# A change to a kernel

A Trainium2 kernel in Tile. Each change is traced through the code before it is run; then its result is given, and at the end why.

## The inputs

From the reference program:

~~~python
D_MODEL = 2048
BATCH = 1
SEQ = 256
DEPTH = 1
GRID_W = 64
CTX_LEN = 256
CONV_WIDTH = D_MODEL // 2
CONV_TAPS = 3
N_DIFF_HEADS = 8
DIFF_HEAD_DIM = 64
ATTN_WIDTH = N_DIFF_HEADS * 2 * DIFF_HEAD_DIM
ROPE_THETA = 10000.0
AXIS_ROT = DIFF_HEAD_DIM // 2
Q_BLOCK = 128
RMS_EPS = 1e-6
QK_SCALE = DIFF_HEAD_DIM ** -0.5
A_OFF = 0
Q_OFF = A_OFF + 4 * CONV_WIDTH
K_OFF = Q_OFF + ATTN_WIDTH
V_OFF = K_OFF + ATTN_WIDTH
ZB_OFF = V_OFF + ATTN_WIDTH
G_OFF = ZB_OFF + ATTN_WIDTH
PROJ_COLS = G_OFF + 2 * D_MODEL
kernel_name = "hybrid_shortconv_diffattn_dit_block"
_drawn_inputs = setup_inputs
def setup_inputs(seed: int = 0) -> dict:
    key = jax.random.key(seed)
    ks = jax.random.split(key, 14)
    f32 = jnp.float32
    x = jax.random.normal(ks[0], (BATCH, SEQ, D_MODEL), f32)
    c = jax.random.normal(ks[1], (BATCH, D_MODEL), f32)
    ctx = jax.random.normal(ks[2], (BATCH, CTX_LEN, D_MODEL), f32)
    c_ctx = jax.random.normal(ks[3], (D_MODEL,), f32)
    w_ada = jax.random.normal(ks[4], (DEPTH, D_MODEL, 3 * D_MODEL), f32) * (0.5 * D_MODEL ** -0.5)
    b_ada = jax.random.normal(ks[5], (DEPTH, 3 * D_MODEL), f32) * 0.01
    w_in = jax.random.normal(ks[6], (DEPTH, D_MODEL, PROJ_COLS), f32) * (D_MODEL ** -0.5)
    conv_w = jax.random.normal(ks[7], (DEPTH, CONV_TAPS, CONV_WIDTH), f32) * (CONV_TAPS ** -0.5)
    diff_lambda = jax.random.normal(ks[8], (DEPTH, 4, DIFF_HEAD_DIM), f32) * 0.1
    subln_w = 1.0 + 0.01 * jax.random.normal(ks[9], (DEPTH, 2 * DIFF_HEAD_DIM), f32)
    w_out_a = jax.random.normal(ks[10], (DEPTH, CONV_WIDTH, D_MODEL), f32) * (CONV_WIDTH ** -0.5)
    w_out_b = jax.random.normal(ks[11], (DEPTH, ATTN_WIDTH, D_MODEL), f32) * (ATTN_WIDTH ** -0.5)
    w_o = jax.random.normal(ks[12], (DEPTH, D_MODEL, D_MODEL), f32) * (D_MODEL ** -0.5)
    final_norm_w = 1.0 + 0.01 * jax.random.normal(ks[13], (D_MODEL,), f32)
    return {"x": x, "c": c, "ctx": ctx, "c_ctx": c_ctx, "w_ada": w_ada, "b_ada": b_ada,
            "w_in": w_in, "conv_w": conv_w, "diff_lambda": diff_lambda, "subln_w": subln_w,
            "w_out_a": w_out_a, "w_out_b": w_out_b, "w_o": w_o, "final_norm_w": final_norm_w}
def setup_inputs(seed=0):
    import zlib
    import numpy as np
    out = dict(_drawn_inputs(seed))
    spreads = {}
    factors = {'b_ada': 7.352, 'diff_lambda': 8.0, 'subln_w': 8.0, 'final_norm_w': 5.563}
    for name, (base, spread) in spreads.items():
        noise = np.random.default_rng([zlib.crc32(name.encode()), seed]).standard_normal(out[name].shape)
        drawn = base * np.exp(spread * noise) if base else spread * noise
        out[name] = __import__('jax').numpy.asarray(drawn.astype(out[name].dtype))
    for name, factor in factors.items():
        out[name] = (out[name] * factor).astype(out[name].dtype)
    return out
~~~

## The kernel

This version passes the check below.

~~~python
import math
from contextlib import ExitStack
import numpy as np
import concourse.bass as bass
import concourse.tile as tile
from concourse import mybir
from concourse._compat import with_exitstack
F32 = mybir.dt.float32
F32R = mybir.dt.float32r
BF16 = mybir.dt.bfloat16
AF = mybir.ActivationFunctionType
ALU = mybir.AluOpType
AX = mybir.AxisListType
P = 128
D = 2048
T = 256
KT = D // P
GROUPS = [(k, 1) for k in range(4)] + [(k, 2) for k in range(4, 16, 2)]
CONVW = 1024
NH = 8
HD = 64
A_XA, A_GB, A_GC, A_ZA = 0, 1024, 2048, 3072
Q_OFF, K_OFF, V_OFF, ZB_OFF, G_OFF = 4096, 5120, 6144, 7168, 8192
EPS = 1e-6
QK_SCALE = HD ** -0.5
LAM_INIT = 0.8 - 0.6 * math.exp(0.0)
C_ID, C_ONE, C_COS, C_SIN = 0, 128, 256, 512
C_ALL = 768
RAWB, ADAB, T1B = 6, 6, 3
AHEAD = 4
ATT0, ATTS = 4, 4
KEEP, LAG = 8, 3
WARM = 20
STAT = 2
GLAG = 4
SC = 3
FIRST = (0, 0, 5, 7)
def shape_constants():
    f = np.float32
    rows = T // 64
    row = np.repeat(np.arange(rows, dtype=f), 64)
    col = np.tile(np.arange(64, dtype=f), rows)
    inv = np.power(f(10000.0), -np.arange(0, 32, 2, dtype=f) / f(32)).astype(f)
    ar, ac = row[:, None] * inv, col[:, None] * inv
    ang = np.concatenate([ar, ar, ac, ac], axis=-1).astype(f)
    cos, sin = np.cos(ang).astype(f), np.sin(ang).astype(f)
    sign = np.where((np.arange(64) % 32) < 16, f(-1), f(1))
    k = np.zeros((P, C_ALL), f)
    k[:, C_COS:C_COS + T] = np.concatenate([cos.T, cos.T], 0)
    k[:, C_SIN:C_SIN + T] = np.concatenate([(sin * sign).T, (sin * sign).T], 0)
    k[:, C_ONE:C_ONE + P] = 1.0
    k[:, C_ID:C_ID + P] = np.eye(P, dtype=f)
    return k
@with_exitstack
def block_kernel(ctx: ExitStack, tc: tile.TileContext, x, c, cx, c_ctx, w_ada, b_ada, w_in, conv_w,
                 diff_lambda, subln_w, w_out_a, w_out_b, w_o, final_w, consts, out):
    nc = tc.nc
    V, A, G, E = nc.vector, nc.scalar, nc.gpsimd, nc.tensor
    one = ctx.enter_context(tc.tile_pool(name="one", bufs=1))
    wp = ctx.enter_context(tc.tile_pool(name="wp", bufs=4))
    sm = ctx.enter_context(tc.tile_pool(name="sm", bufs=2))
    early = ExitStack()
    p1 = early.enter_context(tc.tile_pool(name="p1", bufs=2))
    ps = ctx.enter_context(tc.tile_pool(name="ps", bufs=8, space=bass.MemoryType.PSUM))
    def bank(name):
        return ps.tile([P, 512], F32, tag="bank", name=name)
    specs, made = {}, {}
    def later(name, shape, tag, dtype=F32):
        specs[name] = (shape, dtype, tag)
        def get():
            if name not in made:
                made[name] = one.tile(shape, dtype, tag=tag, name=name)
            return made[name]
        return get
    plan = []
    def do(fn, *args):
        plan.append((None, lambda _, fn=fn, args=args: fn(*args)))
    def use(spec, fn):
        plan.append((spec, fn))
    def split(raw, hi, lo):
        A.copy(hi, raw)
        V.tensor_tensor(lo, raw, hi.bitcast(F32), op=ALU.subtract)
    def piece(w, k0, nk, c0, name, dst=None):
        return (w, k0, nk, c0, 512, name, True, dst)
    def rawpiece(w, k0, nk, c0, width, name, take=None):
        return (w, k0, nk, c0, width, name, False, take)
    room = {True: RAWB, False: ADAB}
    def run_plan():
        loads = [s for s, _ in plan if s is not None]
        kind = [s[6] or s[3] >= 2 * D for s in loads]
        queue = {t: [n for n in range(len(loads)) if kind[n] == t] for t in (True, False)}
        open_, raws, parts = {True: 0, False: 0}, {}, {}
        state = {"split": 0}
        def advance(done):
            while True:
                n = state["split"]
                if n in raws and n < done + AHEAD:
                    name, two, dst = loads[n][5:]
                    if two:
                        nk = loads[n][2]
                        hi, lo = dst() if dst else (wp.tile([P, nk, 512], F32R, tag="hi", name=f"hi_{name}"),
                                                    wp.tile([P, nk, 512], F32R, tag="lo", name=f"lo_{name}"))
                        split(raws.pop(n), hi, lo)
                        parts[n] = (hi, lo)
                        open_[True] -= 1
                    elif dst:
                        dst(raws.pop(n))
                        parts[n] = None
                        open_[kind[n]] -= 1
                    else:
                        parts[n] = raws.pop(n)
                    state["split"] += 1
                    continue
                ready = [q[0] for t, q in queue.items() if q and open_[t] < room[t]]
                if not ready:
                    return
                n = min(ready)
                w, k0, nk, c0, width, name = loads[n][:6]
                pool, tag = (wp, "raw") if kind[n] else (p1, "ada")
                raw = pool.tile([P, nk, width], F32, tag=tag, name=f"raw_{name}", bufs=RAWB if pool is wp else ADAB)
                nc.sync.dma_start(raw, w[k0 * P:(k0 + nk) * P, c0:c0 + width].rearrange("(k p) n -> p k n", p=P))
                raws[n] = raw
                queue[kind[n]].pop(0)
                open_[kind[n]] += 1
        n = 0
        for spec, fn in plan:
            if spec is None:
                fn(None)
            else:
                advance(n)
                fn(parts.pop(n))
                if not spec[6] and not spec[7]:
                    open_[kind[n]] -= 1
                n += 1
    cst = one.tile([P, C_COS], F32, name="cst")
    rot = one.tile([P, 2 * T], F32, tag="rot", name="rot")
    nc.scalar.dma_start(cst, consts[:, 0:C_COS])
    cosT, sinT = rot[:, 0:T], rot[:, T:2 * T]
    ones, ident = cst[:, C_ONE:C_ONE + P], cst[:, C_ID:C_ID + P]
    half = D // 2
    xins = {}
    def load_tokens(s, t):
        for n in range(2):
            if s == 0:
                if n == 0:
                    whole = one.tile([P, 2, half], F32, tag=f"vv{t}", name=f"xin{s}{t}")
                xin = whole[:, n]
            else:
                pool, tag, bufs = ((wp, "raw", RAWB), (wp, "raw", RAWB), (p1, "ada", ADAB), (p1, "hctx", 2))[t * 2 + n]
                xin = pool.tile([P, half], F32, tag=tag, name=f"xin{s}{t}{n}", bufs=bufs)
            nc.sync.dma_start(xin, (x, cx)[s][0, t * P:(t + 1) * P, n * half:(n + 1) * half])
            xins[s, t, n] = xin
    for t in range(2):
        load_tokens(0, t)
    H = one.tile([P, KT, 2, T], F32R, name="H")
    hc = {}
    NC, NV = 32, 73
    cv = one.tile([NC, P], F32, tag="kT0", name="cv")
    vec = one.tile([NV, P], F32, tag="kT1", name="vec")
    nc.scalar.dma_start(cv[0:16, :], c.rearrange("b (k p) -> (b k) p", p=P))
    nc.scalar.dma_start(cv[16:32, :], c_ctx.rearrange("(k p) -> k p", p=P))
    nc.scalar.dma_start(vec[0:48, :], b_ada.rearrange("b (k p) -> (b k) p", p=P))
    nc.scalar.dma_start(vec[48:72, :], conv_w.rearrange("b t (k p) -> (b t k) p", p=P))
    nc.scalar.dma_start(vec[72:73, :], subln_w)
    csg = one.tile([P, 32], F32, name="csg")
    nlam = one.tile([P, 1], F32, name="nlam")
    V.memset(nlam, 1.0)
    A.activation(csg[:, 0:1], nlam, AF.Sigmoid)
    ct = one.tile([P, NC], F32, name="ct")
    vt = one.tile([P, NV], F32, name="vt")
    bT, convT = vt[:, 0:48], vt[:, 48:72]
    subT = one.tile([P, 1], F32, name="subT")
    cT = one.tile([P, P], F32, name="cT")
    cond = cT[:, 0:2 * KT].rearrange("p (k s) -> p k s", s=2)
    G.memset(cT, 0.0)
    warm = bank("warm")
    for n in range(WARM):
        E.matmul(warm[:, 0:P], cT, cT, start=True, stop=True)
    def columns(dst, src, n):
        pt = bank("cols")
        E.transpose(pt[:, :n], src, ident[0:n, 0:n])
        V.tensor_copy(dst, pt[:, :n])
    def condition():
        columns(ct, cv, NC)
        A.activation(csg, ct, AF.Sigmoid)
        V.tensor_tensor(cond.rearrange("p k s -> p s k"), ct.rearrange("p (s k) -> p s k", s=2),
                        csg.rearrange("p (s k) -> p s k", s=2), op=ALU.mult)
        A.activation(nlam, csg[:, 0:1], AF.Sqrt)
    def vectors():
        columns(vt, vec, NV)
        V.tensor_scalar(subT, vt[:, 72:73], 1.0 - LAM_INIT, None, op0=ALU.mult)
    def load_late():
        nc.sync.dma_start(rot, consts[:, C_COS:C_ALL])
        dl = sm.tile([P, 4, HD], F32, tag="b2", name="dl")
        nc.sync.dma_start(dl, diff_lambda.rearrange("b f d -> b (f d)").broadcast_to([P, 4 * HD])
                          .rearrange("p (f d) -> p f d", d=HD))
        dl2 = dl.rearrange("p (a b) d -> p a b d", b=2)
        lam2 = sm.tile([P, 2], F32, tag="lam", name="lam2")
        V.tensor_tensor(dl2[:, :, 0, :], dl2[:, :, 0, :], dl2[:, :, 1, :], op=ALU.mult)
        V.tensor_reduce(lam2, dl2[:, :, 0, :], AX.X, ALU.add)
        A.activation(lam2, lam2, AF.Exp)
        V.tensor_tensor(nlam, lam2[:, 1:2], lam2[:, 0:1], op=ALU.subtract)
        V.tensor_scalar(nlam, nlam, -LAM_INIT, None, op0=ALU.add)
    def rstd_of(ssq, n, width, name, pool=sm):
        w = pool.tile([P, 4, width], F32, tag="rs", name=f"{name}_w")
        v, s, r, t = (w[:, i, :] for i in range(4))
        V.tensor_scalar(v, ssq, 1.0 / n, EPS, op0=ALU.mult, op1=ALU.add)
        A.activation(s, v, AF.Sqrt)
        V.reciprocal(r, s)
        V.tensor_tensor(t, r, r, op=ALU.mult)
        V.scalar_tensor_tensor(t, t, -0.5, v, op0=ALU.mult, op1=ALU.mult)
        V.scalar_tensor_tensor(r, t, 1.5, r, op0=ALU.add, op1=ALU.mult)
        return r
    XT = [one.tile([P, KT // 2, T], F32, tag=f"xt{n}", name=f"XT{n}") for n in range(4)]
    def xt(s, k, n):
        return XT[2 * s + k // 8][:, k % 8:k % 8 + n, :]
    def pair(name):
        return sm.tile([P, 2, T], F32, tag="t1", bufs=T1B, name=name)
    both_rows = pair("rstd")
    rows = [both_rows[:, s, :] for s in range(2)]
    stats = {}
    def transpose_tokens(s):
        ssq = sm.tile([P, 2, 2], F32, tag="ssq", name=f"ssq{s}")
        tot = sm.tile([P, 2], F32, tag="tot", name=f"tot{s}")
        for t in range(2):
            xin = [xins.pop((s, t, n)) for n in range(2)]
            junk = sm.tile([P, 2, half], BF16, tag="b4", name=f"junk{s}{t}")
            for n in range(2):
                V.scalar_tensor_tensor(junk[:, n], xin[n], 1.0, xin[n], op0=ALU.mult, op1=ALU.mult,
                                       accum_out=ssq[:, t, n:n + 1])
            for g in range(KT // 4):
                if (t, g) == (1, STAT):
                    V.tensor_tensor(tot, ssq[:, :, 0], ssq[:, :, 1], op=ALU.add)
                    r = rstd_of(tot, D, 2, f"r{s}")
                pt = bank(f"xt_{s}{t}{g}")
                for i in range(4):
                    E.transpose(pt[:, i * P:(i + 1) * P], xin[g // 2][:, (g % 2 * 4 + i) * P:(g % 2 * 4 + i + 1) * P],
                                ident)
                A.copy(xt(s, g * 4, 4)[:, :, t * P:(t + 1) * P], pt.rearrange("p (k q) -> p k q", q=P))
        diags = pair(f"diag{s}")
        diag = [diags[:, t, 0:P] for t in range(2)]
        for t in range(2):
            V.tensor_scalar(diag[t], ident, r[:, t:t + 1], None, op0=ALU.mult)
        stats[s] = diag
        if s:
            room.update({True: RAWB, False: ADAB})
    def spread_rows(s):
        pr = bank(f"rows{s}")
        for t in range(2):
            E.matmul(pr[:, t * P:(t + 1) * P], ones, stats[s][t], start=True, stop=True)
        A.copy(rows[s], pr[:, 0:T])
    def load_context():
        load_tokens(1, 0)
        load_tokens(1, 1)
    scT = one.tile([P, KT, 2], F32, name="scT")
    shT = one.tile([P, KT, 2], F32, name="shT")
    def ada_items(k0, nk, part):
        width = nk * P
        per = {1: 8, 2: 4, 3: 2, 4: 2}[nk]
        box = {}
        items = []
        def fn(kk):
            def f(raw):
                if kk == 0:
                    box["pa"] = bank(f"ada_{part}_{k0}")
                pa = box["pa"]
                for i in range(per):
                    k = kk + i
                    q = 32 * (k % 4)
                    E.matmul(pa[q:q + 32, 0:width], cT[:, 2 * k:2 * k + 32], raw[:, i, :], start=k < 4, stop=k >= KT - 4)
                if kk + per == KT:
                    box["row"] = sm.tile([P, width], F32, tag="b2", name=f"arow_{part}_{k0}")
                    A.copy(box["row"], pa[:, 0:width])
            return f
        def finish():
            row = box["row"]
            pt = bank(f"adat_{part}_{k0}")
            for i in range(nk):
                E.transpose(pt[:, i * P:(i + 1) * P], row[:, i * P:(i + 1) * P], ident)
            sums = sm.tile([P, nk, 2], F32, tag="adas", name=f"adas_{part}_{k0}")
            V.tensor_reduce(sums, pt[:, 0:width].rearrange("p (k j a) -> p k a j", j=4, a=32)[:, :, 0:2, :], AX.X, ALU.add)
            dst = (shT, scT)[part][:, k0:k0 + nk, :]
            b = bT[:, part * KT + k0:part * KT + k0 + nk].unsqueeze(2).broadcast_to([P, nk, 2])
            V.scalar_tensor_tensor(dst, sums, float(part), b, op0=ALU.add, op1=ALU.add)
        for kk in range(0, KT, per):
            items.append((rawpiece(w_ada[0], kk, per, part * D + k0 * P, width, f"ada{part}_{k0}_{kk}"), fn(kk)))
        return items, finish
    scaled = {}
    def modulate_scale(k0, nk, streams=(0, 1)):
        for s in streams:
            hf = scaled[k0, s] = sm.tile([P, nk, T], F32, tag="b4", name=f"hf{k0}{s}")
            for i in range(nk):
                V.scalar_tensor_tensor(hf[:, i, :], xt(s, k0 + i, 1)[:, 0, :], scT[:, k0 + i, s:s + 1], rows[s],
                                       op0=ALU.mult, op1=ALU.mult)
    def modulate_shift(k0, nk, streams=(0, 1)):
        for s in streams:
            hf, dst = scaled.pop((k0, s)), H[:, k0:k0 + nk]
            if s:
                dst = p1.tile([P, nk, 2, T], F32R, tag="hctx", name=f"hctx{k0}")
                hc.update({k0 + i: dst[:, i] for i in range(nk)})
            for i in range(nk):
                sh, hi, lo = shT[:, k0 + i, s:s + 1], dst[:, i, 0, :], dst[:, i, 1, :]
                A.activation(hi, hf[:, i, :], AF.Identity, bias=sh)
                V.scalar_tensor_tensor(lo, hf[:, i, :], sh, hi.bitcast(F32), op0=ALU.add, op1=ALU.subtract)
    kT = [later(f"kT{j}", [P, 4, 2, T], f"kT{j}") for j in range(2)]
    vv = [later(f"vv{j}", [P, 4, 512], f"vv{j}") for j in range(2)]
    def stream(s, k):
        return hc[k] if s else H[:, k]
    def cuts(k0, nk):
        return [(k, min(2, k0 + nk - k)) for k in range(k0, k0 + nk, 2)]
    def value_mms(pb, parts, i, b, k, first, last):
        hi, lo = parts
        ts = slice((b % 2) * P, (b % 2) * P + P)
        h = stream(b // 2, k)
        hh, hl = h[:, 0, ts], h[:, 1, ts]
        for n, (l, r) in enumerate(((hh, hi[:, i, :]), (hh, lo[:, i, :]), (hl, hi[:, i, :]))):
            E.matmul(pb, l, r, start=first and n == 0, stop=last and n == 2)
    def key_mms(pb, parts, i, ct, s, k, first, last):
        hi, lo = parts
        cs = slice(ct * P, (ct + 1) * P)
        h = stream(s, k)
        for n, (l, r) in enumerate(((hi, h[:, 0, :]), (hi, h[:, 1, :]), (lo, h[:, 0, :]))):
            E.matmul(pb[:, s * T:(s + 1) * T], l[:, i, cs], r, start=first and n == 0, stop=last and n == 2)
    def first_keys(parts, j, s):
        for ct in range(4):
            pb = bank(f"k_{j}{ct}{s}")
            key_mms(pb, parts, 0, ct, s, 0, True, True)
            A.copy(kT[j]()[:, ct, s, :], pb[:, s * T:(s + 1) * T])
    def first_values(parts, j, s):
        for b in (2 * s, 2 * s + 1):
            pb = bank(f"v_{j}{b}")
            value_mms(pb, parts, 0, b, 0, True, True)
            A.copy(vv[j]()[:, b, :], pb)
    def key_steps(k0, nk, j):
        box, held, last = {}, [], k0 + nk
        def step(kk, per, s, ct):
            parts = held[(kk - k0) // 2]
            if (s, kk) == (0, k0):
                box[ct] = bank(f"k{k0}_{j}{ct}")
            for i in range(per):
                key_mms(box[ct], parts, i, ct, s, kk + i, kk + i == k0, kk + i == last - 1)
            if s and kk + per == last:
                dst = kT[j]()[:, ct].rearrange("p s t -> p (s t)")
                V.tensor_tensor(dst, box[ct], dst, op=ALU.add)
        out = []
        for kk, per in cuts(k0, nk):
            out.append((piece(w_in[0], kk, per, K_OFF + j * 512, f"k{j}_{kk}"), held.append))
            out += [(None, lambda _, a=(kk, per, 0, ct): step(*a)) for ct in range(4)]
        for ct in range(4):
            out += [(None, lambda _, a=(kk, per, 1, ct): step(*a)) for kk, per in cuts(k0, nk)]
        return out
    def value_steps(k0, nk, j):
        box, held = {}, []
        def step(kk, per, b):
            if kk == k0:
                box[b] = bank(f"v{k0}_{j}{b}")
            for i in range(per):
                value_mms(box[b], held[-1], i, b, kk + i, kk + i == k0, kk + i == k0 + nk - 1)
            if kk + per == k0 + nk:
                dst = vv[j]()[:, b, :]
                V.tensor_tensor(dst, box[b], dst, op=ALU.add)
        out = []
        for kk, per in cuts(k0, nk):
            out.append((piece(w_in[0], kk, per, V_OFF + j * 512, f"v{j}_{kk}"), held.append))
            out += [(None, lambda _, a=(kk, per, b): step(*a)) for b in range(4)]
        return out
    def project_items(w, c0, nk, mov, evac, name):
        box = {}
        def fn(kk):
            def f(parts):
                hi, lo = parts
                for q in range(2):
                    if kk == 0:
                        box[q] = bank(f"{name}_{q}")
                    for c in range(2):
                        out, cs = box[q][:, c * T:(c + 1) * T], slice((2 * q + c) * P, (2 * q + c + 1) * P)
                        for i in range(2):
                            m = mov(kk + i)
                            for n, (l, r) in enumerate(((hi, m[:, 0, :]), (hi, m[:, 1, :]), (lo, m[:, 0, :]))):
                                E.matmul(out, l[:, i, cs], r, start=c + kk + i + n == 0,
                                         stop=c == 1 and kk + i == nk - 1 and n == 2)
                    if kk + 2 == nk:
                        evac(q, box[q].rearrange("p (c t) -> p c t", c=2))
            return f
        return [(piece(w, kk, 2, c0, f"{name}_{kk}"), fn(kk)) for kk in range(0, nk, 2)]
    def h_lat(k):
        return H[:, k]
    def rope(dst, t, name):
        n = t.shape[1]
        cos, sin = (r.unsqueeze(1).broadcast_to([P, n, T]) for r in (cosT, sinT))
        sh = pair(f"rope_{name}")[:, 0:n, :]
        V.stream_shuffle(sh, t, [i ^ 16 for i in range(32)])
        V.tensor_tensor(sh, sh, sin, op=ALU.mult)
        V.tensor_tensor(dst, t, cos, op=ALU.mult)
        V.tensor_tensor(dst, dst, sh, op=ALU.add)
    late = {}
    middle = ExitStack()
    def open_middle():
        late["pa"] = middle.enter_context(tc.tile_pool(name="pa", bufs=2))
        late["ossq"] = late["pa"].tile([P, 2 * NH], F32, tag="ossq", bufs=1, name="ossq")
        late["zs"] = late["pa"].tile([P, NH, T], F32, tag="zs", bufs=1, name="zs")
    def open_late():
        late["M"] = ctx.enter_context(tc.tile_pool(name="p2", bufs=1)).tile([P, KT, 2, T], F32R, name="M")
    room.update({True: RAWB - 2, False: ADAB - 1})
    do(condition)
    do(transpose_tokens, 0)
    do(vectors)
    (scale, scale_end), (shift, shift_end) = ada_items(*GROUPS[0], 1), ada_items(*GROUPS[0], 0)
    for n, it in enumerate(scale + shift):
        use(*it)
        if n == 0:
            do(load_context)
        if n == len(scale):
            do(spread_rows, 0)
            do(scale_end)
            do(modulate_scale, 0, 1, (0,))
    do(shift_end)
    do(modulate_shift, 0, 1, (0,))
    held = []
    for n, (off, j) in enumerate(((K_OFF, 0), (K_OFF, 1), (V_OFF, 0), (V_OFF, 1))):
        def first(parts, f=(first_keys, first_values)[n // 2], j=j):
            f(parts, j, 0)
            held.append((f, parts, j))
        use(piece(w_in[0], 0, 1, off + j * 512, f"first{n}"), first)
    do(transpose_tokens, 1)
    def first_context(n):
        f, parts, j = held[n]
        f(parts, j, 1)
    (scale, scale_end), (shift, shift_end) = ada_items(*GROUPS[1], 1), ada_items(*GROUPS[1], 0)
    steps = [(spread_rows, 1), (modulate_scale, 0, 1, (1,)), (modulate_shift, 0, 1, (1,))]
    steps += [(first_context, n) for n in range(4)]
    steps[SC:SC] = [(scale_end,), (modulate_scale, *GROUPS[1])]
    order = list(zip(FIRST, scale + shift))
    for n in range(len(steps) + 1):
        for at, it in order:
            if at == n:
                use(*it)
        if n < len(steps):
            do(*steps[n])
    do(shift_end)
    do(modulate_shift, *GROUPS[1])
    for n, g in enumerate(GROUPS[1:]):
        nxt, tails = [], {}
        if n + 2 < len(GROUPS):
            (scale, scale_end), (shift, shift_end) = ada_items(*GROUPS[n + 2], 1), ada_items(*GROUPS[n + 2], 0)
            nxt = scale + shift
        kv = key_steps(*g, 0) + key_steps(*g, 1) + value_steps(*g, 0) + value_steps(*g, 1)
        done, total = 0, len(nxt)
        for i, it in enumerate(kv):
            use(*it)
            for f in tails.pop(i, []):
                do(*f)
            while done < total and done * (len(kv) - KEEP) < total * (i + 1):
                use(*nxt[done])
                done += 1
                if done == len(scale):
                    tails[i + LAG] = [(scale_end,), (modulate_scale, *GROUPS[n + 2])]
                if done == total:
                    tails[i + LAG] = [(shift_end,), (modulate_shift, *GROUPS[n + 2])]
        assert not tails
    do(load_late)
    do(early.close)
    do(open_middle)
    def rope_k(h):
        kl = kT[h // 4]()[:, h % 4:h % 4 + 1, 0, :]
        rope(kl, kl, f"k{h}")
    qT = later("qT", [P, NH, T], "xt0")
    def q_evac(j):
        def f(q, pb):
            h = j * 4 + 2 * q
            rope(qT()[:, h:h + 2, :], pb, f"q{h}")
        return f
    for j in range(2):
        for n, it in enumerate(project_items(w_in[0], Q_OFF + j * 512, KT, h_lat, q_evac(j), f"q{j}")):
            use(*it)
            if j and n in (1, 4):
                do(rope_k if n == 1 else lambda h: split_head(h), 0)
    def osb(t):
        return qT().rearrange("p h (t e) -> p t h e", e=P)[:, t]
    att, parts_of = {}, {}
    def split_head(h):
        k, q = kT[h // 4]()[:, h % 4].rearrange("p s t -> p (s t)"), qT()[:, h, :]
        ks = late["pa"].tile([P, 2, 512], F32R, tag="ks", name=f"ks{h}")
        qh = late["pa"].tile([P, 2, T], F32R, tag="qh", name=f"qh{h}")
        ql = late["pa"].tile([P, T], F32R, tag="ql", name=f"ql{h}")
        halves = (slice(0, HD), slice(HD, P))
        for m in range(2):
            own, other = halves[m], halves[1 - m]
            A.copy(ks[own, m, :], k[own, :])
            V.tensor_tensor(ks[other, m, :], k[own, :], ks[own, m, :].bitcast(F32), op=ALU.subtract)
            A.copy(qh[own, m, :], q[own, :])
            A.copy(qh[other, m, :], q[own, :])
            V.tensor_tensor(ql[own, :], q[own, :], qh[own, m, :].bitcast(F32), op=ALU.subtract)
        parts_of[h] = ks, qh, ql
    def scores(h, t):
        n = f"{h}{t}"
        ks, qh, ql = parts_of[h]
        e = sm.tile([P, 2, 512], F32, tag="b4", name=f"e{n}")
        sums = late["pa"].tile([P, 2], F32, tag="sums", name=f"sums{n}")
        mx = late["pa"].tile([P, 2], F32, tag="mx", name=f"mx{n}")
        both = [bank(f"sc{n}{m}") for m in range(2)]
        for m in range(2):
            E.matmul(both[m], qh[:, m, t * P:(t + 1) * P], ks[:, m, :], start=True, stop=False)
        for m in range(2):
            rows = slice(m * HD, (m + 1) * HD)
            E.matmul(both[m], ql[rows, t * P:(t + 1) * P], ks[rows, m, :], start=False, stop=True)
        for m, sc in enumerate(both):
            V.tensor_reduce(mx[:, m:m + 1], sc, AX.X, ALU.max)
            V.tensor_scalar(mx[:, m:m + 1], mx[:, m:m + 1], -QK_SCALE, None, op0=ALU.mult)
            A.activation(e[:, m, :], sc, AF.Exp, bias=mx[:, m:m + 1], scale=QK_SCALE, accum_out=sums[:, m:m + 1])
        r = late["pa"].tile([P, 2], F32, tag="rr", name=f"rr{n}")
        V.reciprocal(r, sums)
        V.tensor_scalar(r[:, 1:2], r[:, 1:2], nlam, None, op0=ALU.mult)
        A.mul(e[:, 1, :], e[:, 1, :], r[:, 1:2])
        V.scalar_tensor_tensor(e[:, 0, :], e[:, 0, :], r[:, 0:1], e[:, 1, :], op0=ALU.mult, op1=ALU.add)
        att[h, t] = e
    def probs_t(h, t):
        n = f"{h}{t}"
        e = att[h, t]
        tp = bank(f"aT{n}")
        for kb in range(4):
            E.transpose(tp[:, kb * P:(kb + 1) * P], e[:, 0, kb * P:(kb + 1) * P], ident)
        aT = sm.tile([P, 4, P], F32, tag="b2", name=f"aT{n}")
        A.copy(aT, tp.rearrange("p (k q) -> p k q", q=P))
        att[h, t] = aT
    def mix(h, t):
        aT = att.pop((h, t))
        po = bank(f"o{h}{t}")
        for kb in range(4):
            E.matmul(po[:, 0:P], aT[:, kb, :], vv[h // 4]()[:, kb, (h % 4) * P:(h % 4 + 1) * P], start=kb == 0, stop=kb == 3)
        V.tensor_copy(osb(t)[:, h, :], po[:, 0:P])
        junk = late["pa"].tile([P, P], BF16, tag="ojunk", bufs=1, name=f"ojunk{h}{t}")
        A.activation(junk, po[:, 0:P], AF.Square, accum_out=late["ossq"][:, t * NH + h:t * NH + h + 1])
    U = [later(f"U{j}", [P, 4, 2, T], f"xt{2 + j}", F32R) for j in range(2)]
    ya_all = later("ya", [P, 8, T], "xt1")
    def conv_items(j):
        def ya(q):
            return ya_all()[:, j * 4 + 2 * q:j * 4 + 2 * q + 2, :]
        def xa(q, pb):
            A.copy(ya(q), pb)
        def gc(q, pb):
            u, y = pair(f"u{j}{q}"), ya(q)
            V.tensor_tensor(u, pb, y, op=ALU.mult)
            for c in range(2):
                w = [convT[:, tap * 8 + j * 4 + 2 * q + c:][:, 0:1] for tap in range(3)]
                V.tensor_scalar(y[:, c, :], u[:, c, :], w[1], None, op0=ALU.mult)
                for to, of, tap in ((slice(1, T), slice(0, T - 1), 0), (slice(0, T - 1), slice(1, T), 2)):
                    V.scalar_tensor_tensor(y[:, c, to], u[:, c, of], w[tap], y[:, c, to], op0=ALU.mult, op1=ALU.add)
        def gb(q, pb):
            V.tensor_tensor(ya(q), pb, ya(q), op=ALU.mult)
        def za(q, pb):
            sg = pair(f"zas{j}{q}")
            A.activation(sg, pb, AF.Sigmoid)
            V.tensor_tensor(sg, pb, sg, op=ALU.mult)
            V.tensor_tensor(ya(q), sg, ya(q), op=ALU.mult)
            split(ya(q), U[j]()[:, 2 * q:2 * q + 2, 0, :], U[j]()[:, 2 * q:2 * q + 2, 1, :])
        items = []
        for off, f, nm in ((A_XA, xa, "xa"), (A_GC, gc, "gc"), (A_GB, gb, "gb"), (A_ZA, za, "za")):
            items += project_items(w_in[0], off + j * 512, KT, h_lat, f, f"{nm}{j}")
        return items
    def zb_evac(j):
        def f(q, pb):
            h = j * 4 + 2 * q
            sg = pair(f"zbs{h}")
            A.activation(sg, pb, AF.Sigmoid)
            V.scalar_tensor_tensor(late["zs"][:, h:h + 2, :], pb, subT, sg, op0=ALU.mult, op1=ALU.mult)
        return f
    OB = [later(f"OB{j}", [P, 4, 2, T], f"kT{j}", F32R) for j in range(2)]
    def head_norm():
        r = rstd_of(late["ossq"], P, 2 * NH, "ro", late["pa"])
        for t in range(2):
            V.tensor_tensor(osb(t), osb(t), r[:, t * NH:(t + 1) * NH].unsqueeze(2).broadcast_to([P, NH, P]), op=ALU.mult)
    def head_out(h):
        tp = bank(f"oT{h}")
        for n in range(4):
            E.transpose(tp[:, n * P:(n + 1) * P], osb(n % 2)[:, h + n // 2, :], ident)
        g, ob = pair(f"og{h}"), OB[h // 4]()[:, h % 4:h % 4 + 2]
        V.tensor_tensor(g, tp.rearrange("p (c t) -> p c t", c=2), late["zs"][:, h:h + 2, :], op=ALU.mult)
        split(g, ob[:, :, 0, :], ob[:, :, 1, :])
    units = [(h, t) for h in range(NH) for t in range(2)]
    stages = {}
    for n, u in enumerate(units):
        for lag, f in ((0, scores), (4, probs_t), (5, mix)):
            stages.setdefault(ATT0 + ATTS * n + lag, []).insert(0, (f, u))
    for h in range(1, NH):
        stages.setdefault(ATT0 + ATTS * 2 * h - 4, []).append((rope_k, (h,)))
        stages.setdefault(ATT0 + ATTS * 2 * h - 2, []).append((split_head, (h,)))
    zb_items = [it for j in range(2) for it in project_items(w_in[0], ZB_OFF + j * 512, KT, h_lat, zb_evac(j), f"zb{j}")]
    for n, it in enumerate(zb_items + conv_items(0) + conv_items(1)):
        use(*it)
        for f, u in stages.pop(n, []):
            do(f, *u)
    assert not stages
    do(head_norm)
    gm = later("gm", [P, 8, T], "xt1")
    def merge_items(j):
        def gate(q, pb):
            A.activation(gm()[:, 2 * q:2 * q + 2, :], pb, AF.Sigmoid)
        def first(q, pb):
            V.tensor_tensor(gm()[:, 4 + 2 * q:6 + 2 * q, :], pb, gm()[:, 2 * q:2 * q + 2, :], op=ALU.mult)
        def second(q, pb):
            t, k, M = pair(f"z{j}{q}"), j * 4 + 2 * q, late["M"]
            V.tensor_tensor(t, pb, gm()[:, 2 * q:2 * q + 2, :], op=ALU.mult)
            V.tensor_tensor(t, t, gm()[:, 4 + 2 * q:6 + 2 * q, :], op=ALU.add)
            split(t, M[:, k:k + 2, 0, :], M[:, k:k + 2, 1, :])
        return (project_items(w_in[0], G_OFF + j * 512, KT, h_lat, gate, f"ga{j}")
                + project_items(w_out_a[0], j * 512, 8, lambda k: U[k // 4]()[:, k % 4], first, f"ya{j}")
                + project_items(w_in[0], G_OFF + D + j * 512, KT, h_lat, gate, f"gb{j}")
                + project_items(w_out_b[0], j * 512, 8, lambda k: OB[k // 4]()[:, k % 4], second, f"yb{j}"))
    gate_bc = later("gate_bc", [P, D], "vv0")
    gate_parts = later("gate_parts", [P, 2, 2, 512], "vv1", F32R)
    fw = later("fw", [P, D], "xt0")
    def load_rows():
        nc.sync.dma_start(gate_bc(), b_ada[:, 2 * D:3 * D].broadcast_to([P, D]))
        nc.sync.dma_start(fw(), final_w.unsqueeze(0).broadcast_to([P, D]))
    do(load_rows)
    def gate_items(j):
        box = {}
        def take(kk):
            def f(raw):
                if kk == 0:
                    box["acc"] = sm.tile([P, 512], F32, tag="b2", name=f"gacc{j}")
                acc = box["acc"]
                for i in range(2):
                    cs = cond[:, kk + i, 0:1]
                    if kk + i == 0:
                        V.tensor_scalar(acc, raw[:, i, :], cs, None, op0=ALU.mult)
                    else:
                        V.scalar_tensor_tensor(acc, raw[:, i, :], cs, acc, op0=ALU.mult, op1=ALU.add)
                if kk + 2 == KT:
                    split(acc, *(gate_parts()[:, j % 2, n, :] for n in range(2)))
            return f
        return [(rawpiece(w_ada[0], kk, 2, 2 * D + j * 512, 512, f"gate{j}_{kk}", take(kk)), lambda _: None)
                for kk in range(0, KT, 2)]
    def ones_r():
        late["ones"] = one.tile([P, P], F32R, tag="rot", name="ones_r")
        A.copy(late["ones"], ones)
    def gate_spread(j):
        pg = bank(f"gbc{j}")
        for n in range(2):
            E.matmul(pg, late["ones"], gate_parts()[:, j % 2, n, :], start=n == 0, stop=n == 1)
        gsl = gate_bc()[:, j * 512:(j + 1) * 512]
        V.tensor_tensor(gsl, pg, gsl, op=ALU.add)
    for j in range(4):
        gi = gate_items(j)
        for n, it in enumerate(merge_items(j)):
            use(*it)
            if j == 0 and n < NH and n % 2 == 0:
                do(head_out, n)
            if j == 0 and n == NH:
                do(middle.close)
                do(open_late)
                do(ones_r)
            if n == GLAG and j:
                do(gate_spread, j - 1)
            if n % 3 == 2:
                use(*gi.pop(0))
        assert not gi
    yo = [later(f"yo{t}", [P, D], ("xt1", "vv1")[t]) for t in range(2)]
    fss = [one.tile([P, 5], F32, name=f"fssq{t}") for t in range(2)]
    def load_residual(t):
        nc.sync.dma_start(yo[t](), x[0, t * P:(t + 1) * P, :])
    do(load_residual, 0)
    def out_mm(pb, t, k, hi, lo, i, c0=0, width=512):
        ts = slice(t * P, (t + 1) * P)
        hh, hl = late["M"][:, k, 0, ts], late["M"][:, k, 1, ts]
        for n, (l, r) in enumerate(((hh, hi), (hh, lo), (hl, hi))):
            E.matmul(pb[:, 0:width], l, r[:, i, c0:c0 + width], start=k == 0 and n == 0, stop=k == KT - 1 and n == 2)
    def out_evac(pb, c0, width, t, slot):
        cs = slice(c0, c0 + width)
        y = yo[t]()[:, cs]
        g = sm.tile([P, width], F32, tag="b2", name=f"fg{slot}{t}")
        V.tensor_tensor(g, pb[:, 0:width], gate_bc()[:, cs], op=ALU.mult)
        V.tensor_tensor(y, y, g, op=ALU.add)
        if width < 512:
            V.scalar_tensor_tensor(g, y, 1.0, y, op0=ALU.mult, op1=ALU.mult, accum_out=fss[t][:, slot:slot + 1])
            G.tensor_tensor(y, y, fw()[:, cs], op=ALU.mult)
        else:
            A.activation(g, y, AF.Square, accum_out=fss[t][:, slot:slot + 1])
            V.tensor_tensor(y, y, fw()[:, cs], op=ALU.mult)
    def out_items(j):
        box = {}
        def fn(kk):
            def f(parts):
                hi, lo = parts
                for t in range(2):
                    if kk == 0:
                        box[t] = bank(f"f{j}{t}")
                    for i in range(2):
                        out_mm(box[t], t, kk + i, hi, lo, i)
                    if kk + 2 == KT:
                        out_evac(box[t], j * 512, 512, t, j)
            return f
        return [(piece(w_o[0], kk, 2, j * 512, f"o{j}_{kk}"), fn(kk)) for kk in range(0, KT, 2)]
    def finish(t, count):
        tot = sm.tile([P, 1], F32, tag="tot", name=f"ftot{t}")
        V.tensor_reduce(tot, fss[t][:, 0:count], AX.X, ALU.add)
        r = rstd_of(tot, D, 1, f"rf{t}")
        for n, (c0, c1) in enumerate(((0, D // 2), (D // 2, D))):
            y = yo[t]()[:, c0:c1]
            if n:
                A.mul(y, y, r)
            else:
                V.tensor_scalar(y, y, r, None, op0=ALU.mult)
            (nc.sync, nc.scalar)[n].dma_start(out[0, t * P:(t + 1) * P, c0:c1], y)
    def last_items(j):
        hi_all = H.rearrange("p k a t -> p k (a t)")
        held, box = [], {}
        def fn(kk):
            def f(parts):
                held.append((kk, parts))
                if kk == 0:
                    box[0] = bank(f"f{j}0")
                for i in range(2):
                    out_mm(box[0], 0, kk + i, *parts, i)
                if kk + 2 == KT:
                    out_evac(box[0], j * 512, 512, 0, j)
                    for n in range(2):
                        pb = bank(f"f{j}1{n}")
                        for k2, p2 in held:
                            for i in range(2):
                                out_mm(pb, 1, k2 + i, *p2, i, n * 256, 256)
                        if n == 0:
                            finish(0, 4)
                        out_evac(pb, j * 512 + n * 256, 256, 1, j + n)
                    finish(1, 5)
            return f
        return [(piece(w_o[0], kk, 2, j * 512, f"o{j}_{kk}",
                       lambda kk=kk: (hi_all[:, kk:kk + 2, :],
                                      (U + OB)[kk // 4]().rearrange("p k a t -> p k (a t)")[:, kk % 4:kk % 4 + 2, :])),
                 fn(kk))
                for kk in range(0, KT, 2)]
    for j in range(3):
        for n, it in enumerate(out_items(j)):
            use(*it)
            if (j, n) == (0, GLAG):
                do(gate_spread, 3)
                do(load_residual, 1)
    for it in last_items(3):
        use(*it)
    run_plan()
_INS = ['x', 'c', 'ctx', 'c_ctx', 'w_ada', 'b_ada', 'w_in', 'conv_w', 'diff_lambda', 'subln_w',
        'w_out_a', 'w_out_b', 'w_o', 'final_norm_w']
def kernel(**inputs):
    import concourse.bacc as _bacc
    from concourse.bass_utils import run_bass_kernel_spmd as _run
    nc = _bacc.Bacc("TRN2", target_bir_lowering=False, num_devices=1)
    arrays, args = {}, []
    given = {n: np.ascontiguousarray(inputs[n]) for n in _INS} | {"consts": shape_constants()}
    for name, a in given.items():
        arrays[f"in_{name}_dram"] = a
        args.append(nc.dram_tensor(f"in_{name}_dram", a.shape, mybir.dt.from_np(a.dtype), kind="ExternalInput").ap())
    args.append(nc.dram_tensor("out_0_dram", (1, T, D), F32, kind="ExternalOutput").ap())
    with tile.TileContext(nc) as tc:
        block_kernel(tc, *args)
    r = _run(nc, [arrays], core_ids=[0])
    return r.results[0]["out_0_dram"]
~~~

## The check

Each version is built for the chip and then run in the instruction-level simulator with its race detector on. The run must end, and the outputs must be finite and agree with the reference within bounds. A version can fail by a data race, a semaphore race, a deadlock, NaN or inf, wrong values, a read of memory that it has not written, or a refusal by the build. The simulator fills memory that was never written with NaN and refuses most reads of bytes that still belong to an earlier tile. Tile gives a tile its slot at its first write; tiles of one tag take their slots in the order in which the code first writes them, while other ready work may be reordered; a deadlock over slots is found when the kernel is built.

## Change 1, to the kernel above

~~~diff
--- before.py
+++ after.py
@@ -54,7 +54,7 @@
 @with_exitstack
 def block_kernel(ctx: ExitStack, tc: tile.TileContext, x, c, cx, c_ctx, w_ada, b_ada, w_in, conv_w,
                  diff_lambda, subln_w, w_out_a, w_out_b, w_o, final_w, consts, out):
-    nc = tc.nc
+    nc = tc.nc; ctx.enter_context(tc.manual_schedule(engines={mybir.EngineType.DVE}))
     V, A, G, E = nc.vector, nc.scalar, nc.gpsimd, nc.tensor
     one = ctx.enter_context(tc.tile_pool(name="one", bufs=1))
     wp = ctx.enter_context(tc.tile_pool(name="wp", bufs=4))
~~~

### Trace

1. The diff has one hunk. `nc = tc.nc; ctx.enter_context(tc.manual_schedule(engines={mybir.EngineType.DVE}))` enters a context for the vector engine at the top of the kernel, held until `ctx` closes. No tile, bank, tag, shape, index or operand changes. By its name and argument, it takes the engine's instructions out of the scheduler's reordering and leaves them in the order the code writes them. Its body is not printed; that reading is the basis below.

2. Legality: `tc` is the TileContext, `mybir` is imported, and `ctx` is the ExitStack from `with_exitstack`. No operand or space total moves. The Trainium skill's architecture page says each engine has its own instruction stream, synchronized only through semaphores, so one engine's fixed order can be held up by a wait for work queued behind it.

3. Question: does the written order of vector instructions anywhere place a tile's first write before the vector work that frees its slot? Among the candidates are these tags with vector writes: "lo" (pool `wp`, 4 slots), "t1" (3), "b4" and "b2" (2 each). The "lo" tag is written by `split`, called from `advance` ahead of use: `if n in raws and n < done + AHEAD`, with AHEAD = 4.

4. Load numbers. `GROUPS[0]` has nk = 1, so per = 8: two scale and two shift loads, 0 to 3. The four `first{n}` pieces are 4 to 7. `GROUPS[1]` gives ada loads 8 to 11. The first key piece, `k0_1`, is load 12.

5. Trips of `advance`. advance(1) to advance(4) let indices below 5 to 8 be split, so pieces 4 to 7 take all four "hi" and all four "lo" slots. They are kept: `held.append((f, parts, j))`, and `first_context` reads them again, through `key_mms` or `value_mms` on `hi` and `lo` for stream 1.

6. The next window. advance(5) to advance(7) reach below 9 to 11, covering ada loads 8 to 10, which allocate no "lo". advance(8) reaches below 12: ada 11. advance(9) reaches below 13, so load 12 qualifies if it is in `raws`. The True queue holds 12 next after 7; once 4 to 7 are split, `open_[True]` is 0 and room is 4, so its DMA has been emitted. Loads 8 to 11 also fit the False room of 5 after 0 to 3 are used. So split(12) is emitted inside advance(9).

7. Place of advance(9) in the plan. `FIRST = (0, 0, 5, 7)` puts ada loads 8 and 9 at n = 0, before every entry of `steps`. After the insert at SC = 3, `steps` is: spread_rows 1; modulate_scale s=1; modulate_shift s=1; scale_end; modulate_scale of group 1; first_context 0 to 3 at 5 to 8. Thus `V.tensor_tensor(lo, raw, ...)` for load 12 is written before all of them.

8. What frees the slot. lo12 is the fifth "lo" tile and needs the slot of lo4. The last reader of lo4 is first_context(0), whose matmuls read `hc[0]`. That tile is written in `modulate_shift(0, 1, (1,))`, partly by `V.scalar_tensor_tensor(lo, hf...)`, and its `hf` comes from the vector instruction in `modulate_scale(0, 1, (1,))`. Both are vector instructions behind lo12.

9. Could another slot come first? lo5 to lo7 are read by first_context(1) to (3), which need the same `hc[0]`. Every slot therefore depends on later vector work. Without the context, lo12 can sit until a slot frees while ready modulate instructions go ahead, so the original completes. With vector order fixed, lo12 waits for lo4, lo4 for first_context(0), that for `hc[0]`, and `hc[0]` for a vector instruction behind lo12. The cycle is closed.

10. Other places. In key_steps an ada load comes in while one piece is held, but the window starts with that ada, so at most three new pieces join the held one: four slots, which fits. Values and data dependencies are untouched, so a wrong result or race has no source here.

11. Weighing: the cycle at lo12 does not depend on timing, and slot deadlocks are found at build time. The remaining doubt is what the context does exactly. The forecast is a deadlock.

Verdict before the run: it deadlocks (chance of passing: 6 in 100).

### Result

The version deadlocked.

~~~text
DeadlockException: Deadlock detected!
Tile hi_k0_1_465 (needed by I-467, InstTensorCopy from kernel.py::81) is waiting for a slot of tag 'hi' of pool 'wp' (bufs=4); all of that tag's slots are held by hi_first0_240, hi_first1_258, hi_first2_286, hi_first3_311.
Tile raw_v0_2_471 (needed by I-472, InstDMACopy from kernel.py::121) is waiting for a slot of tag 'raw' of pool 'wp' (bufs=6); all of that tag's slots are held by raw_k0_1_246, raw_k0_2_452, raw_k1_1_264, raw_k1_2_454, raw_v0_1_292, raw_v1_1_317.
Tile raw_ada0_3_0_631 (needed by I-632, InstDMACopy from kernel.py::121) is waiting for a slot of tag 'ada' of pool 'p1' (bufs=6); all of that tag's slots are held by raw_ada0_2_0_469, raw_ada0_2_8_501, raw_ada1_2_0_315, raw_ada1_2_8_450, raw_ada1_3_0_552, raw_ada1_3_8_598.
Tile ones_r_6859 (needed by I-6860, InstTensorCopy from kernel.py::637) is waiting for a slot of tag 'rot' of pool 'one' (bufs=1); all of that tag's slots are held by rot_73.
Tile gate_bc_6528 (needed by I-6529, InstDMACopy from kernel.py::614) is waiting for a slot of tag 'vv0' of pool 'one' (bufs=1); all of that tag's slots are held by vv0_365.
If the tiles on a line above must be live at the same time, raise bufs= for their tag or give some of them another tag.
  line 754, in kernel: with tile.TileContext(nc) as tc:
~~~

## Trying a fix

Steps 6 to 9 found this fault. The message names its ScalarE half: hi_k0_1_465 is load 12's pair, and hi_first0_240 to hi_first3_311 are loads 4 to 7, kept in held. The split of load 12 must be written after first_context releases a pair.

~~~diff
--- before.py
+++ after.py
@@ -95,5 +95,6 @@
             while True:
                 n = state["split"]
-                if n in raws and n < done + AHEAD:
+                pairs = len(held) + sum(isinstance(v, tuple) for v in parts.values())
+                if n in raws and n < done + AHEAD and (not loads[n][6] or loads[n][7] or pairs < 4):
                     name, two, dst = loads[n][5:]
                     if two:
@@ -425,5 +426,5 @@
     do(transpose_tokens, 1)
     def first_context(n):
-        f, parts, j = held[n]
+        f, parts, j = held.pop(0)
         f(parts, j, 1)
     (scale, scale_end), (shift, shift_end) = ada_items(*GROUPS[1], 1), ada_items(*GROUPS[1], 0)
~~~

The trips for loads 9 and 10 see four kept pairs and pass over load 12. The trip for load 11 comes after two contexts, sees two, and writes the split behind the vector work that frees lo4. Ada loads 8 to 11 are not blocked, and later windows count at most three pairs before each split, so no needed piece is missing. No space is added. The risk is another vector order cycle that this one hid. Chance of passing: 85 in 100.

The patched version passed the check.

The run confirms that one delayed split is enough and that no second ordering cycle was hidden; the patched version was not run on a chip. The patch cures the fault and keeps the vector engine pinned throughout. It gives up the early split of load 12, which moves from the trip for load 9 to the trip for load 11. The count omits pieces kept in the inner `held` of `key_steps`; there the window alone bounds them. The try's "must be written after first_context releases a pair" is stricter than the fault asks: in the vector order the split has only to stand behind the stream 1 work of `modulate_scale` and `modulate_shift` that `hc[0]` needs, since the matmuls and copies of `first_context` run on engines that are not pinned.

## Why change 1 failed

In a pinned order, an instruction that waits for a slot must not stand ahead of work on the same engine that the slot's release needs. The rule follows from the order the code writes and from slots being given at first write; the operand another engine writes counts too, since the vector subtract reads `hi`. Before the change, ready vector work of the modulate steps could pass the waiting subtract.

On a chip. The build stops while the instructions are being ordered, so no program exists and nothing reaches a chip.

The trace in hindsight. The forecast was right. Steps 7 to 9 decided it, and they hold. The trace followed "lo" where the message stops at "hi"; both tags have four slots and the same four loads in them.

Step 6 is false in "once 4 to 7 are split, `open_[True]` is 0": each split lets a new load in. After load 4 is split in advance(1), the count falls to 3 and load 12 brings it back to 4. Load 12 was therefore emitted earlier than the step says, and its conclusion stands.

The result bears out step 1's reading of the context, which step 11 left in doubt, for this fault. Step 10 looked at little of the later phases; the patched version passed with the vector order still pinned through them, so they held no further deadlock.

To carry over. When an engine's order is pinned in a kernel that emits work ahead, check for every early write that the readers freeing its slot, and the work they need, do not stand behind it on that engine; include operands another engine writes.
